# A change to a kernel

A Trainium2 kernel in Tile for eight cores. Each change is traced through the code before it is run; then its result is given, and at the end why.

## The inputs

From the reference program:

~~~python
D_MODEL = 1024
BATCH = 1
SEQ = 2048
DEPTH = 1
ATTN_HEADS = 8
ATTN_KV_HEADS = 2
ATTN_HEAD_DIM = 64
WINDOW = 128
DN_HEADS = 4
DN_KEY_DIM = 128
DN_VALUE_DIM = 128
CONV_WIDTH = 4
CHUNK = 64
D_FF = 4 * D_MODEL
LN_EPS = 1e-5
RMS_EPS = 1e-6
DEEPNORM_ALPHA = (2 * DEPTH) ** 0.25
DEEPNORM_BETA = (8 * DEPTH) ** -0.25
ATTN_Q_W = ATTN_HEADS * ATTN_HEAD_DIM
ATTN_KV_W = ATTN_KV_HEADS * ATTN_HEAD_DIM
DN_QK_W = DN_HEADS * DN_KEY_DIM
DN_V_W = DN_HEADS * DN_VALUE_DIM
DN_CONV_W = 2 * DN_QK_W + DN_V_W
GATE_W = 2 * D_MODEL
SPLIT_POINTS = (
    ATTN_Q_W,
    ATTN_Q_W + ATTN_KV_W,
    ATTN_Q_W + 2 * ATTN_KV_W,
    ATTN_Q_W + 2 * ATTN_KV_W + DN_CONV_W,
    ATTN_Q_W + 2 * ATTN_KV_W + DN_CONV_W + DN_V_W,
    ATTN_Q_W + 2 * ATTN_KV_W + DN_CONV_W + DN_V_W + DN_HEADS,
    ATTN_Q_W + 2 * ATTN_KV_W + DN_CONV_W + DN_V_W + 2 * DN_HEADS,
)
IN_WIDTH = ATTN_Q_W + 2 * ATTN_KV_W + DN_CONV_W + DN_V_W + 2 * DN_HEADS + GATE_W
~~~

The reference program's inputs, by name, type and shape, before any split over the cores:

~~~text
x: bfloat16 [1, 2048, 1024]
w_in: bfloat16 [1, 1024, 4872]
conv_w: bfloat16 [1, 4, 1536]
attn_sinks: bfloat16 [1, 8]
dn_a_log: bfloat16 [1, 4]
dn_dt_bias: bfloat16 [1, 4]
dn_norm_w: bfloat16 [1, 128]
w_attn_out: bfloat16 [1, 512, 1024]
w_dn_out: bfloat16 [1, 512, 1024]
w_out: bfloat16 [1, 1024, 1024]
ln1_g: bfloat16 [1, 1024]
ln1_b: bfloat16 [1, 1024]
w_up: bfloat16 [1, 1024, 4096]
w_down: bfloat16 [1, 4096, 1024]
ln2_g: bfloat16 [1, 1024]
ln2_b: bfloat16 [1, 1024]
~~~

## The kernel

This version passes the check below. Parts that the changes do not touch are left out, as marked.

~~~python
import numpy as np
import ml_dtypes
import concourse.bass as bass
from concourse import mybir
from concourse.kernels.custom_comms.mesh import tile_mesh_allgather_device
from concourse.libnrt import PhysicalAddress, get_dma_mask_from_physical, logical_to_physical_core_id
BF = mybir.dt.bfloat16
F32 = mybir.dt.float32
I32 = mybir.dt.int32
AF = mybir.ActivationFunctionType
ALU = mybir.AluOpType
AX = mybir.AxisListType
ALPHA = 2.0 ** 0.25
GROUPS = [list(range(8))]
LEVELS = [1, 2, 4, 8, 16, 32, 64]
def input_shard_spec():
    return {}
def _consts():
    r = np.arange(128)[:, None]
    c = np.arange(128)[None, :]
    cols = []
    cols.append((r <= c).astype(np.float32))
    cols.append((r > c).astype(np.float32))
    for b in LEVELS:
        same = (r // (2 * b)) == (c // (2 * b))
# ... lines 26 to 30 left out
def kernel(tc, ins, outs):
    nc = tc.nc
    V, S, T, G = nc.vector, nc.scalar, nc.tensor, nc.gpsimd
# ... lines 34 to 43 left out
    with ExitStack() as es:
        cst = es.enter_context(tc.tile_pool(name="cst", bufs=1))
        wp = es.enter_context(tc.tile_pool(name="wp", bufs=7))
        pp = es.enter_context(tc.tile_pool(name="pp", bufs=2, space=bass.MemoryType.PSUM))
        def ps(shape, dt=F32, tag="c"):
            return pp.tile(shape, dt, name="ps" + tag, tag=tag, bufs=4 if tag == "c" else 2)
        def wload(src, k, n, split=0):
            w = wp.tile([128, 4096], BF, name="wch", tag="w")
            wv = w[:, : k * n].rearrange("p (k n) -> p k n", k=k)
            if split:
                for c in range(split):
                    nn = n // split
                    nc.sync.dma_start(out=wv[:, :, c * nn:(c + 1) * nn], in_=src[:, :, c * nn:(c + 1) * nn])
            else:
                nc.sync.dma_start(out=wv, in_=src)
            return wv
        cpool = es.enter_context(ExitStack())
        xown = cst.tile([128, 2, 1024], BF, name="xown")
        mix = cpool.enter_context(tc.tile_pool(name="mix", bufs=1))
        tmp = cpool.enter_context(tc.tile_pool(name="tmp", bufs=3))
        every = mix.tile([128, 8, 1024], BF, name="every")
        def b2(name, shape=(128, 1024)):
            return tmp.tile(list(shape), BF, name=name, tag="b2", bufs=5)
        def q2(name, shape=(128, 1024)):
            return tmp.tile(list(shape), BF, name=name, tag="q2", bufs=3)
        def p1(name, shape):
            return tmp.tile(list(shape), BF, name=name, tag="p1", bufs=3)
        xh = b2("xh")
        cw = mix.tile([48, 128], BF, name="cw")
        wba = mix.tile([128, 8, 8], BF, name="wba")
        sm = mix.tile([128, 4 + 4 + 8 + 128], BF, name="sm")
        xr = x_d[bass.ds(pid * 256, 256), :].rearrange("(t p) d -> p t d", p=128)
        nc.scalar.dma_start(out=cw[:], in_=ins["conv_w"][0].rearrange("k (t p) -> (k t) p", p=128))
        nc.sync.dma_start(out=xown[:, 0, :], in_=xr[:, 0, :])
        nc.scalar.dma_start(out=wba[:], in_=win_d[:, :, 2816:2824])
        nc.sync.dma_start(out=xown[:, 1, :], in_=xr[:, 1, :])
        nc.sync.dma_start(out=xh[:], in_=x_d[bass.ds(((pid + 7) % 8) * 256 + 128, 128), :])
        nc.scalar.dma_start(out=sm[:, 0:4], in_=ins["dn_a_log"][0].partition_broadcast(128))
# ... lines 82 to 84 left out
        ctab = cst.tile([128, cn.shape[1]], BF, name="ctab")
        cd = nc.inline_tensor(cn, name="ctab_const")
        nc.sync.dma_start(out=ctab[:], in_=cd[:, :])
        wv_ = wload(win_d[:, :, 1792:2304], 8, 512)
        wg = [None] * 4
        def load_gate(ci):
            wg[ci] = wload(win_d[:, :, 2824 + ci * 512:2824 + (ci + 1) * 512], 8, 512)
        wq = wload(win_d[:, :, 768:1280], 8, 512)
        nc.sync.dma_start(out=sm[:, 8:16], in_=ins["attn_sinks"][0].partition_broadcast(128))
        nc.sync.dma_start(out=sm[:, 16:144], in_=ins["dn_norm_w"][0].partition_broadcast(128))
        wkv = wload(win_d[:, :, 512:768], 8, 256)
        waq = wp.tile([128, 8, 4, 2, 64], BF, name="waq", tag="w")
        for gg in (0, 1):
            for k in range(8):
                nc.sync.dma_start(out=waq[:, k, :, gg, :], in_=win_d[:, k, gg * 256:(gg + 1) * 256].rearrange("p (j d) -> p j d", j=4))
        wz = wload(win_d[:, :, 2304:2816], 8, 512)
        load_gate(2)
        load_gate(3)
        load_gate(0)
        load_gate(1)
        wao = wload(wao_d, 4, 1024)
        lnw = cst.tile([128, 2, 1024], BF, name="lnw")
        for i, nme in enumerate(("ln1_g", "ln1_b")):
            nc.sync.dma_start(out=lnw[:, i, :], in_=ins[nme][0].partition_broadcast(128))
        wdn = wload(wdn_d, 4, 1024)
        wo = [wload(wo_d[:, :, hf * 512:(hf + 1) * 512], 8, 512) for hf in (0, 1)]
        U = ctab[:, 0:128]
        SL = ctab[:, 128:256]
        LM = [ctab[:, 256 + 128 * i:384 + 128 * i] for i in range(7)]
        bm1 = ctab[:, 256 + 896:256 + 896 + 256]
        ones = cst.tile([128, 128], BF, name="ones")
        V.memset(ones[:], 1.0)
        ident = cst.tile([128, 128], BF, name="ident")
        G.memset(ident[:], 0.0)
        G.affine_select(out=ident[:], in_=ident[:], compare_op=ALU.not_equal, fill=1.0, base=0,
                        pattern=[[-1, 128]], channel_multiplier=1)
        ftab = cst.tile([128, 8], F32, name="ftab")
        V.memset(ftab[:], 1.0)
        V.memset(ftab[:, 0:1], 0.0)
        flag = cst.tile([128, 1], F32, name="flag")
        V.tensor_copy(out=flag[:], in_=ftab[:, bass.ds(pid, 1)])
# ... lines 126 to 128 left out
        epsT = cst.tile([128, 1], F32, name="epsT")
        V.memset(epsT[:], 1e-5 / ALPHA ** 2)
        warm = cst.tile([128, 1], F32, name="warm")
        p = ps([128, 48], BF)
        T.transpose(p[:], cw[:], ident[0:48, 0:48])
        cwT = mix.tile([128, 48], F32, name="cwT")
        V.tensor_copy(out=cwT[:], in_=p[:])
        def diag(tile_i, j):
            return every[:, 0:4, :].rearrange("p a b -> p (a b)").rearrange("p (n s) -> p n s", s=128)[:, (tile_i - 4) * 4 + j, :]
        def mk_diag(ti):
            G.tensor_tensor(out=every[:, 0:4, :].rearrange("p a b -> p (a b)").rearrange("p (n s) -> p n s", s=128)[
                :, (ti - 4) * 4:(ti - 4) * 4 + 4, :], in0=ident[:].unsqueeze(1).to_broadcast([128, 4, 128]),
                in1=cwT[:].rearrange("p (j t) -> p j t", j=4)[:, :, ti:ti + 1].to_broadcast([128, 4, 128]), op=ALU.mult)
        for ti in range(4, 12):
            mk_diag(ti)
        xT = mix.tile([128, 8, 384], BF, name="xT")
        for t in (0, 1):
            p = ps([128, 8, 128], BF)
            for k in range(8):
                T.transpose(p[:, k, :], xown[:, t, k * 128:(k + 1) * 128], ident[:])
            V.tensor_copy(out=xT[:, 0:4, 128 + t * 128:256 + t * 128], in_=p[:, 0:4])
            S.copy(out=xT[:, 4:8, 128 + t * 128:256 + t * 128], in_=p[:, 4:8])
        p = ps([128, 8, 128], BF)
        for k in range(8):
            T.transpose(p[:, k, :], xh[:, k * 128:(k + 1) * 128], ident[:])
        V.tensor_scalar(out=xT[:, :, 0:128], in0=p[:], scalar1=flag[:], scalar2=None, op0=ALU.mult)
        p = ps([128, 512], tag="f")
        for i in range(6):
            T.matmul(p[:], lhsT=ones[:], rhs=xown[:, 1, 0:512], start=True, stop=True)
        ea = mix.tile([128, 4], F32, name="ea")
        S.activation(out=ea[:], in_=sm[:, 0:4], func=AF.Exp)
        p = ps([128, 2, 8])
        for t in (0, 1):
            for k in range(8):
                T.matmul(p[:, t, :], lhsT=xT[:, k, 128 + t * 128:256 + t * 128], rhs=wba[:, k, :],
                         start=(k == 0), stop=(k == 7))
        sp = mix.tile([128, 8], F32, name="sp")
        V.tensor_tensor(out=sp[:].rearrange("p (h t) -> p t h", t=2), in0=p[:, :, 4:8],
                        in1=sm[:, 4:8].unsqueeze(1).to_broadcast([128, 2, 4]), op=ALU.add)
        S.activation(out=sp[:], in_=sp[:], func=AF.Softplus)
        bt = mix.tile([128, 8], F32, name="bt")
        S.activation(out=bt[:].rearrange("p (h t) -> p t h", t=2), in_=p[:, :, 0:4], func=AF.Tanh, scale=0.5)
        beta = mix.tile([128, 8], F32, name="beta")
        V.tensor_scalar(out=beta[:], in0=bt[:], scalar1=0.5, scalar2=0.5, op0=ALU.mult, op1=ALU.add)
        beta2 = mix.tile([128, 8], F32, name="beta2")
        V.tensor_scalar(out=beta2[:], in0=bt[:], scalar1=0.25, scalar2=0.25, op0=ALU.mult, op1=ALU.add)
        g = mix.tile([128, 8], F32, name="g")
        V.scalar_tensor_tensor(out=g[:].rearrange("p (h t) -> p h t", t=2),
                               in0=sp[:].rearrange("p (h t) -> p h t", t=2), scalar=-1.0,
                               in1=ea[:].unsqueeze(2).to_broadcast([128, 4, 2]), op0=ALU.mult, op1=ALU.mult)
        ghl = mix.tile([128, 2, 8], BF, name="ghl")
        V.tensor_copy(out=ghl[:, 0, :], in_=g[:])
        V.tensor_tensor(out=ghl[:, 1, :], in0=g[:], in1=ghl[:, 0, :], op=ALU.subtract)
        p = ps([128, 24])
        for i, lt in enumerate((U, SL, ones[:])):
            for j in (0, 1):
                T.matmul(p[:, i * 8:(i + 1) * 8], lhsT=lt, rhs=ghl[:, j, :], start=(j == 0), stop=(j == 1))
        ex = mix.tile([128, 24], F32, name="ex")
        S.activation(out=ex[:], in_=p[:], func=AF.Exp)
        def bc(a):
            return a.unsqueeze(2).to_broadcast([128, 8, 128])
        def v4(a):
            return a.rearrange("p (u s) -> p u s", u=4)
        gS = tmp.tile([128, 2, 1024], BF, name="gS", tag="g4", bufs=1)
        dm = b2("dm")
        for hf in (0, 1):
            sl = slice(hf * 512, (hf + 1) * 512)
            for j in (0, 1):
                V.tensor_tensor(out=v4(gS[:, j, sl]), in0=SL.unsqueeze(1).to_broadcast([128, 4, 128]),
                                in1=ghl[:, j, hf * 4:hf * 4 + 4].unsqueeze(2).to_broadcast([128, 4, 128]), op=ALU.mult)
            p = ps([128, 512], tag="a")
            for j in (0, 1):
                T.matmul(p[:], lhsT=U, rhs=gS[:, j, sl], start=(j == 0), stop=(j == 1))
            S.activation(out=dm[:, sl], in_=p[:], func=AF.Exp)
        def conv_pe(w, wcol, tile_i, dst, tag, tag2):
            p = ps([128, 259], tag=tag)
            for k in range(8):
                T.matmul(p[:], lhsT=w[:, k, wcol:wcol + 128], rhs=xT[:, k, 125:384],
                         start=(k == 0), stop=(k == 7))
            raw = tmp.tile([128, 260], BF, name="raw")
            (S.copy if tile_i % 2 else V.tensor_copy)(out=raw[:, 0:259], in_=p[:])
            p = ps([128, 256], tag=tag2)
            for j in range(4):
                T.matmul(p[:], lhsT=diag(tile_i, j), rhs=raw[:, j:j + 256], start=(j == 0), stop=(j == 3))
            th = tmp.tile([128, 256], F32, name="th", bufs=2)
            S.activation(out=th[:], in_=p[:], func=AF.Tanh, scale=0.5)
            V.scalar_tensor_tensor(out=dst, in0=th[:], scalar=1.0, in1=p[:], op0=ALU.add, op1=ALU.mult)
        def conv_tile(w, wcol, tile_i, dst):
            p = ps([128, 259], tag="f")
            for k in range(8):
                T.matmul(p[:], lhsT=w[:, k, wcol:wcol + 128], rhs=xT[:, k, 125:384],
                         start=(k == 0), stop=(k == 7))
            acc = tmp.tile([128, 256], F32, name="acc", bufs=2)
            S.activation(out=acc[:], in_=p[:, 3:259], func=AF.Copy, scale=cwT[:, 36 + tile_i:37 + tile_i])
            for j in (0, 1, 2):
                V.scalar_tensor_tensor(out=acc[:], in0=p[:, j:j + 256], scalar=cwT[:, j * 12 + tile_i:j * 12 + tile_i + 1],
                                       in1=acc[:], op0=ALU.mult, op1=ALU.add)
            th = tmp.tile([128, 256], F32, name="th", bufs=2)
            S.activation(out=th[:], in_=acc[:], func=AF.Tanh, scale=0.5)
            V.scalar_tensor_tensor(out=dst, in0=th[:], scalar=1.0, in1=acc[:], op0=ALU.add, op1=ALU.mult)
        def rsqrt(dst, x, pool):
            n = x.shape[1]
            i0 = pool.tile([128, n], I32, name="rq_i")
            y = pool.tile([128, n], F32, name="rq_y")
            q = pool.tile([128, n], F32, name="rq_q")
            V.tensor_scalar(out=i0[:], in0=x.bitcast(I32), scalar1=1, scalar2=None, op0=ALU.logical_shift_right)
            V.tensor_scalar(out=y[:].bitcast(I32), in0=i0[:], scalar1=-1.0, scalar2=float(0x5F3759DF),
                            op0=ALU.mult, op1=ALU.add)
            for it in range(2):
                V.tensor_tensor(out=q[:], in0=y[:], in1=y[:], op=ALU.mult)
                V.scalar_tensor_tensor(out=q[:], in0=q[:], scalar=-0.5, in1=x, op0=ALU.mult, op1=ALU.mult)
                V.scalar_tensor_tensor(out=dst if it else y[:], in0=q[:], scalar=1.5, in1=y[:], op0=ALU.add, op1=ALU.mult)
        def ssq_tok(raw, dst, scalar, mul, al, eng):
            sq = al("sq")
            p = ps([128, 8])
            for h in range(4):
                rv = raw[:, h * 256:(h + 1) * 256]
                eng.tensor_tensor(out=sq[:, h * 256:(h + 1) * 256], in0=rv, in1=rv, op=ALU.mult)
                for t in (0, 1):
                    u = h * 2 + t
                    T.matmul(p[:, u:u + 1], lhsT=un(sq, u), rhs=ones[:, 0:1], start=True, stop=True)
            V.tensor_scalar(out=dst, in0=p[:], scalar1=scalar, scalar2=mul, op0=ALU.add, op1=ALU.mult)
        def un(a, u):
            return a[:, u * 128:(u + 1) * 128]
        kT = mix.tile([128, 1024], BF, name="kT")
        for h in range(4):
            conv_pe(wk, h * 128, 4 + h, kT[:, h * 256:(h + 1) * 256], "f", "c")
        kss = mix.tile([128, 8], F32, name="kss")
        ssq_tok(kT, kss[:], 4e-6, 1.0, b2, V)
        br2 = mix.tile([128, 8], F32, name="br2")
        V.reciprocal(out=br2[:], in_=kss[:])
        V.tensor_tensor(out=br2[:], in0=br2[:], in1=beta[:], op=ALU.mult)
        beg = mix.tile([128, 8], F32, name="beg")
        V.tensor_tensor(out=beg[:], in0=br2[:], in1=ex[:, 0:8], op=ALU.mult)
        A = b2("A")
        for hf in (0, 1):
# ... lines 265 to 273 left out
        R = mix.tile([128, 8, 2, 128], BF, name="R")
        kdec = mix.tile([128, 1024], BF, name="kdec")
# ... lines 276 to 279 left out
        S.copy(out=ktv[:].rearrange("p (u s) -> p u s", u=8), in_=p[:])
        idb = ident[:].unsqueeze(1).to_broadcast([128, 4, 128])
        def t1(name):
            return tmp.tile([128, 512], BF, name=name, tag="t1", bufs=10)
        TT = {}
        Tm, Tt = [None, None], [None, None]
        HF = (0, 1)
        for li, b in enumerate(LEVELS):
            am, W, P_, nTt, nTm = [0, 0], [0, 0], [0, 0], [0, 0], [None, None]
            for hf in HF:
                am[hf] = tmp.tile([128, 512], BF, name="am", tag="am", bufs=6)
# ... lines 291 to 293 left out
            if li == 0:
                for hf in HF:
# ... lines 296 to 298 left out
                    nTt[hf] = t1("Tt")
                    V.tensor_tensor(out=v4(nTt[hf][:]), in0=idb, in1=v4(p[:]), op=ALU.subtract)
                    nTm[hf] = t1("Tm")
                    V.tensor_tensor(out=v4(nTm[hf][:]), in0=idb, in1=v4(am[hf][:]), op=ALU.subtract)
            else:
                for hf in HF:
                    p = ps([128, 512])
                    for i in range(4):
                        T.matmul(un(p, i), lhsT=un(am[hf], i), rhs=un(Tt[hf], i), start=True, stop=True)
                    W[hf] = t1("W")
                    V.tensor_tensor(out=v4(W[hf][:]), in0=idb, in1=v4(p[:]), op=ALU.subtract)
                for hf in HF:
                    p = ps([128, 512])
                    for i in range(4):
                        T.matmul(un(p, i), lhsT=un(Tm[hf], i), rhs=un(W[hf], i), start=True, stop=True)
                    nTt[hf] = t1("Tt")
                    S.copy(out=nTt[hf][:], in_=p[:])
                    if li < 6:
                        p = ps([128, 512])
                        for i in range(4):
                            T.matmul(un(p, i), lhsT=un(W[hf], i), rhs=un(Tm[hf], i), start=True, stop=True)
                        nTm[hf] = t1("Tm")
                        (V.tensor_copy if hf else S.copy)(out=nTm[hf][:], in_=p[:])
            Tm, Tt = nTm, nTt
        TT = {0: Tt[0], 1: Tt[1]}
        br = mix.tile([128, 8], F32, name="br")
        rsqrt(br[:], kss[:], mix)
        V.tensor_tensor(out=br[:], in0=br[:], in1=beta2[:], op=ALU.mult)
        vT = b2("vT")
        for h in range(4):
            conv_pe(wv_, h * 128, 8 + h, vT[:, h * 256:(h + 1) * 256], "f", "f")
        def Ttu(u):
            return un(TT[u // 4], u % 4)
        G.tensor_tensor(out=R[:, :, 1, :], in0=ktv[:].rearrange("p (u s) -> p u s", u=8), in1=bc(beg[:]), op=ALU.mult)
        G.tensor_tensor(out=kdec[:].rearrange("p (u s) -> p u s", u=8), in0=ktv[:].rearrange("p (u s) -> p u s", u=8),
                        in1=bc(ex[:, 8:16]), op=ALU.mult)
        for hf in (0, 1):
            p = ps([128, 4, 128], BF, tag="a")
            for i in range(4):
                T.transpose(p[:, i, :], un(vT, hf * 4 + i), ident[:])
            V.tensor_tensor(out=R[:, hf * 4:hf * 4 + 4, 0, :], in0=p[:],
                            in1=br[:, hf * 4:hf * 4 + 4].unsqueeze(2).to_broadcast([128, 4, 128]), op=ALU.mult)
        EI = b2("EI")
        G.tensor_tensor(out=EI[:].rearrange("p (u s) -> p u s", u=8), in0=ident[:].unsqueeze(1).to_broadcast([128, 8, 128]),
                        in1=bc(ex[:, 16:24]), op=ALU.mult)
        uw = mix.tile([128, 8, 256], BF, name="uw")
        for up in range(4):
            p = ps([128, 2, 256])
            for i in (0, 1):
                u = up * 2 + i
                T.matmul(p[:, i, :], lhsT=Ttu(u), rhs=R[:, u].rearrange("p a b -> p (a b)"), start=True, stop=True)
            V.tensor_scalar(out=uw[:, up * 2:up * 2 + 2, 128:256], in0=p[:, :, 128:256], scalar1=-1.0, scalar2=None, op0=ALU.mult)
            S.copy(out=uw[:, up * 2:up * 2 + 2, 0:128], in_=p[:, :, 0:128])
        MT = mix.tile([128, 1024], BF, name="MT")
        MB0 = mix.tile([128, 4, 256], BF, name="MB0")
        for hf in (0, 1):
# ... lines 355 to 367 left out
        pay = mix.tile([128, 1024], BF, name="pay")
# ... lines 369 to 378 left out
        tg = mix.tile([128, 16, 256], BF, name="tg")
        ma = tg[:, 0:8, :]
        def gate_chunk(ci):
            w = wg[ci]
            for pr in (0, 1):
                p = ps([128, 2, 256], tag="f")
                for i in (0, 1):
                    c = (pr * 2 + i) * 128
                    for k in range(8):
                        T.matmul(p[:, i, :], lhsT=w[:, k, c:c + 128], rhs=xT[:, k, 128:384], start=(k == 0), stop=(k == 7))
                S.activation(out=tg[:, ci * 4 + pr * 2:ci * 4 + pr * 2 + 2, :], in_=p[:], func=AF.Tanh, scale=0.5)
        nwT = mix.tile([128, 1024], BF, name="nwT")
        for hf in (0, 1):
            p = ps([128, 512])
            for i in range(4):
                u = hf * 4 + i
                T.matmul(un(p, i), lhsT=R[:, u, 1, :], rhs=Ttu(u), start=True, stop=True)
            S.activation(out=nwT[:, hf * 512:(hf + 1) * 512], in_=p[:], func=AF.Copy, scale=-1.0)
        qT = q2("qT")
        for h in range(4):
            conv_tile(wq, h * 128, h, qT[:, h * 256:(h + 1) * 256])
        eqo = mix.tile([128, 8], F32, name="eqo")
        ssq_tok(qT, eqo[:], 4e-6, 128 * 128e-6, q2, G)
        dmT = q2("dmT")
        for hf in (0, 1):
            p = ps([128, 512])
            for i in range(4):
                u = hf * 4 + i
                for j in (0, 1):
                    T.matmul(un(p, i), lhsT=un(gS[:, j], u), rhs=U, start=(j == 0), stop=(j == 1))
            S.activation(out=dmT[:, hf * 512:(hf + 1) * 512], in_=p[:], func=AF.Exp)
        G.affine_select(out=dmT[:].rearrange("p (u s) -> p u s", u=8), in_=dmT[:].rearrange("p (u s) -> p u s", u=8),
                        compare_op=ALU.is_ge, fill=0.0, base=0, pattern=[[0, 8], [1, 128]], channel_multiplier=-1)
        aT = mix.tile([128, 1024], BF, name="aT")
        for hf in (0, 1):
            sl = slice(hf * 512, (hf + 1) * 512)
            p = ps([128, 512])
            for i in range(4):
                u = hf * 4 + i
                T.matmul(un(p, i), lhsT=un(kT, u), rhs=un(qT, u), start=True, stop=True)
            V.tensor_tensor(out=aT[:, sl], in0=p[:], in1=dmT[:, sl], op=ALU.mult)
        gb = tmp.tile([128, 2, 1024], BF, name="gb", tag="g4", bufs=1)
        for j in (0, 1):
            G.tensor_copy(out=gb[:, j].rearrange("p (u s) -> p u s", u=8), in_=bc(ghl[:, j, :]))
        eGb = q2("eGb")
        qgT = mix.tile([128, 1024], BF, name="qgT")
        for hf in (0, 1):
            sl = slice(hf * 512, (hf + 1) * 512)
            p = ps([128, 512])
            for i in range(4):
                u = hf * 4 + i
                for j in (0, 1):
                    T.matmul(un(p, i), lhsT=un(gb[:, j], u), rhs=U, start=(j == 0), stop=(j == 1))
            S.activation(out=eGb[:, sl], in_=p[:], func=AF.Exp)
            V.tensor_tensor(out=qgT[:, sl], in0=qT[:, sl], in1=eGb[:, sl], op=ALU.mult)
        aqT = mix.tile([128, 4, 256], BF, name="aqT")
        for j in range(4):
            p = ps([128, 256], tag="f")
            for k in range(8):
                lt = waq[:, k, j].rearrange("p g d -> p (g d)")
                T.matmul(p[:], lhsT=lt, rhs=xT[:, k, 128:384], start=(k == 0), stop=(k == 7))
            S.copy(out=aqT[:, j, :], in_=p[:])
        akT = mix.tile([128, 384], BF, name="akT")
        p = ps([128, 384], tag="f")
        for k in range(8):
            T.matmul(p[:], lhsT=wkv[:, k, 0:128], rhs=xT[:, k, :], start=(k == 0), stop=(k == 7))
        S.copy(out=akT[:], in_=p[:])
        av = mix.tile([128, 3, 128], BF, name="av")
        p = ps([128, 3, 128], tag="f")
        for t in range(3):
            for k in range(8):
                T.matmul(p[:, t, :], lhsT=xT[:, k, t * 128:(t + 1) * 128], rhs=wkv[:, k, 128:256],
                         start=(k == 0), stop=(k == 7))
        S.copy(out=av[:], in_=p[:])
        bm0 = mix.tile([128, 256], BF, name="bm0")
        nbig = mix.tile([128, 1], F32, name="nbig")
        G.tensor_scalar(out=nbig[:], in0=flag[:], scalar1=1e30, scalar2=-1e30, op0=ALU.mult, op1=ALU.add)
        G.tensor_copy(out=bm0[:], in_=bm1)
        G.tensor_scalar(out=bm0[:, 0:128], in0=bm1[:, 0:128], scalar1=nbig[:], scalar2=None, op0=ALU.min)
        sink = mix.tile([128, 8], F32, name="sink")
        G.tensor_copy(out=sink[:], in_=sm[:, 8:16])
        oaT = mix.tile([128, 4, 256], BF, name="oaT")
        for t in (0, 1):
            bmk = bm0[:] if t == 0 else bm1
            oa = tmp.tile([128, 512], BF, name="oa", bufs=2)
            for gg in (0, 1):
                hs = slice(gg * 4, gg * 4 + 4)
                mx = tmp.tile([128, 4], F32, name="mx", bufs=2)
                sb = []
# ... lines 468 to 475 left out
                nm = tmp.tile([128, 4], F32, name="nm", bufs=2)
                V.scalar_tensor_tensor(out=nm[:], in0=mx[:], scalar=0.125, in1=sink[:, hs], op0=ALU.mult, op1=ALU.max)
                V.tensor_scalar(out=nm[:], in0=nm[:], scalar1=-1.0, scalar2=None, op0=ALU.mult)
                rs = tmp.tile([128, 4], F32, name="rs", bufs=2)
                P = tmp.tile([128, 4, 256], BF, name="P", bufs=2)
# ... lines 481 to 483 left out
                esk = tmp.tile([128, 4], F32, name="esk", bufs=2)
# ... lines 485 to 493 left out
                pT = tmp.tile([128, 2, 4, 128], BF, name="pT", bufs=2)
# ... lines 495 to 500 left out
                V.tensor_tensor(out=oa[:, gg * 256:(gg + 1) * 256].rearrange("p (h d) -> p h d", h=4), in0=p[:],
                                in1=rs[:].unsqueeze(2).to_broadcast([128, 4, 64]), op=ALU.mult)
            p = ps([128, 4, 128], BF, tag="a")
            for i in range(4):
                T.transpose(p[:, i, :], oa[:, i * 128:(i + 1) * 128], ident[:])
            S.copy(out=oaT[:, :, t * 128:(t + 1) * 128], in_=p[:])
        zsw = mix.tile([128, 2, 512], BF, name="zsw")
        nwb = mix.tile([128, 128], F32, name="nwb")
        G.tensor_scalar(out=nwb[:], in0=sm[:, 16:144], scalar1=0.5 * 128.0 ** 0.5, scalar2=None, op0=ALU.mult)
        for t in (0, 1):
# ... lines 511 to 513 left out
            zt = tmp.tile([128, 512], F32, name="zt", tag="zt", bufs=1)
            S.activation(out=zt[:], in_=p[:], func=AF.Tanh, scale=0.5)
            V.scalar_tensor_tensor(out=zt[:], in0=zt[:], scalar=1.0, in1=p[:], op0=ALU.add, op1=ALU.mult)
            G.tensor_tensor(out=zsw[:, t].rearrange("p (h d) -> p h d", h=4), in0=zt[:].rearrange("p (h d) -> p h d", h=4),
                            in1=nwb[:].unsqueeze(1).to_broadcast([128, 4, 128]), op=ALU.mult)
        gate_chunk(2)
        gate_chunk(3)
        gate_chunk(0)
        gate_chunk(1)
        for cp in range(4):
            p = ps([128, 2, 256], tag="a")
            for i in (0, 1):
                for k in range(4):
                    T.matmul(p[:, i, :], lhsT=wao[:, k, (cp * 2 + i) * 128:(cp * 2 + i + 1) * 128], rhs=oaT[:, k, :],
                             start=(k == 0), stop=(k == 3))
            V.scalar_tensor_tensor(out=ma[:, cp * 2:cp * 2 + 2, :], in0=tg[:, cp * 2:cp * 2 + 2, :], scalar=1.0, in1=p[:],
                                   op0=ALU.add, op1=ALU.mult)
        post = tc.high_priority()
        post.__enter__()
        def ev(j, h0, n, w):
            return every[:, j].rearrange("p (h w d) -> p h w d", h=4, w=2)[:, h0:h0 + n, w, :]
        for j in range(1, 7):
            for hp in (0, 1):
                p = ps([128, 2, 128])
                T.matmul(p[:], lhsT=ident[:], rhs=ev(j, hp * 2, 2, 1), start=True, stop=False)
                for i in (0, 1):
                    h = hp * 2 + i
                    T.matmul(p[:, i, :], lhsT=ev(j, h, 1, 0)[:, 0, :], rhs=ev(j - 1, h, 1, 1)[:, 0, :],
                             start=False, stop=(i == 1))
                (S.copy if hp else V.tensor_copy)(out=ev(j, hp * 2, 2, 1), in_=p[:])
        S0 = mix.tile([128, 4, 128], BF, name="S0")
        V.tensor_scalar(out=S0[:], in0=every[:, bass.ds((pid + 7) % 8, 1), :].rearrange(
            "p a (h w d) -> p (a h) w d", h=4, w=2)[:, :, 1, :], scalar1=flag[:], scalar2=None, op0=ALU.mult)
        S1 = mix.tile([128, 4, 128], BF, name="S1")
        p = ps([128, 4, 128])
        for h in range(4):
            T.matmul(p[:, h, :], lhsT=un(MT, h * 2), rhs=S0[:, h, :], start=True, stop=False)
            T.matmul(p[:, h, :], lhsT=ident[:], rhs=MB0[:, h, 0:128], start=False, stop=True)
        S.copy(out=S1[:], in_=p[:])
        ogT = mix.tile([128, 4, 256], BF, name="ogT")
        x1 = cst.tile([128, 2, 1024], BF, name="x1")
        x1T = cst.tile([128, 8, 256], BF, name="x1T")
        mT = mix.tile([128, 8, 256], BF, name="mT")
        def layer_norm(zp, fin, gb_, dst, lp):
            n = len(zp)
            st = lp.tile([128, 3, 6], F32, name="bst", bufs=2)
            for i, (a, lo, hi) in enumerate(zp):
                V.bn_stats(out=st[:, i, :], in_=a)
            mv = lp.tile([128, 2], F32, name="mv", bufs=2)
            V.bn_aggr(out=mv[:], in_=st[:, 0:n, :].rearrange("p a b -> p (a b)"))
            rstd = lp.tile([128, 1], F32, name="rstd", bufs=2)
            S.activation(out=rstd[:], in_=mv[:, 1:2], func=AF.Sqrt, bias=epsT[:])
            V.reciprocal(out=rstd[:], in_=rstd[:])
            nmr = lp.tile([128, 1], F32, name="nmr", bufs=2)
            V.scalar_tensor_tensor(out=nmr[:], in0=mv[:, 0:1], scalar=-1.0, in1=rstd[:], op0=ALU.mult, op1=ALU.mult)
            for a, lo, hi, eng in fin:
                xn = lp.tile([128, 512], BF, name="xn", bufs=2 if lp is tmp else 4)
                xv = xn[:, 0:hi - lo]
                if eng == "S":
                    S.activation(out=xv, in_=a, func=AF.Identity, scale=rstd[:], bias=nmr[:])
                else:
                    V.tensor_scalar(out=xv, in0=a, scalar1=mv[:, 0:1], scalar2=rstd[:], op0=ALU.subtract, op1=ALU.mult)
                V.tensor_tensor(out=xv, in0=xv, in1=gb_[:, 0, lo:hi], op=ALU.mult)
                V.tensor_tensor(out=dst[:, lo:hi], in0=xv, in1=gb_[:, 1, lo:hi], op=ALU.add)
        def o_stage(t, Sx):
            vn = p1("vn", (128, 4, 128))
            p = ps([128, 4, 128])
            for h in range(4):
                u = h * 2 + t
                T.matmul(p[:, h, :], lhsT=un(nwT, u), rhs=Sx[:, h, :], start=True, stop=False)
                T.matmul(p[:, h, :], lhsT=Ttu(u), rhs=R[:, u, 0, :], start=False, stop=True)
            V.tensor_copy(out=vn[:], in_=p[:])
            p = ps([128, 4, 128])
            for h in range(4):
                u = h * 2 + t
                T.matmul(p[:, h, :], lhsT=un(qgT, u), rhs=Sx[:, h, :], start=True, stop=False)
                T.matmul(p[:, h, :], lhsT=un(aT, u), rhs=vn[:, h, :], start=False, stop=True)
            return p
        def rms_stage(ops):
            ssq = tmp.tile([128, 8], F32, name="ssq", bufs=1)
            junk = tmp.tile([128, 128], BF, name="junk", bufs=1)
            for t in (0, 1):
                for h in range(4):
                    S.activation(out=junk[:], in_=ops[t][:, h, :], func=AF.Square, accum_out=ssq[:, h * 2 + t:h * 2 + t + 1])
            V.tensor_tensor(out=ssq[:], in0=ssq[:], in1=eqo[:], op=ALU.add)
            rso = tmp.tile([128, 8], F32, name="rso", bufs=1)
            rsqrt(rso[:], ssq[:], tmp)
            for t in (0, 1):
                og = p1("og", (128, 512))
                for h in range(4):
                    V.scalar_tensor_tensor(out=og[:, h * 128:(h + 1) * 128], in0=ops[t][:, h, :],
                                           scalar=rso[:, h * 2 + t:h * 2 + t + 1],
                                           in1=zsw[:, t, h * 128:(h + 1) * 128], op0=ALU.mult, op1=ALU.mult)
                p = ps([128, 4, 128], BF)
                for h in range(4):
                    T.transpose(p[:, h, :], og[:, h * 128:(h + 1) * 128], ident[:])
                S.activation(out=ogT[:, :, t * 128:(t + 1) * 128], in_=p[:], func=AF.Copy, scale=0.5 / ALPHA)
        def merge_stage(t):
            tk = slice(t * 128, (t + 1) * 128)
            for hf in (0, 1):
                p = ps([128, 4, 128], tag="f")
                for i in range(4):
                    c = hf * 4 + i
                    for k in range(4):
                        T.matmul(p[:, i, :], lhsT=wdn[:, k, c * 128:(c + 1) * 128], rhs=ogT[:, k, tk],
                                 start=(k == 0), stop=(k == 3))
                mb = p1("mb", (128, 4, 128))
                V.scalar_tensor_tensor(out=mb[:], in0=tg[:, 8 + hf * 4:12 + hf * 4, tk], scalar=1.0, in1=p[:],
                                       op0=ALU.add, op1=ALU.mult)
                V.tensor_tensor(out=mT[:, hf * 4:hf * 4 + 4, tk], in0=mb[:], in1=ma[:, hf * 4:hf * 4 + 4, tk], op=ALU.add)
        def ln_stage(t):
            tk = slice(t * 128, (t + 1) * 128)
            zp = []
            for hf in (0, 1):
                p = ps([128, 512])
                for k in range(8):
                    T.matmul(p[:], lhsT=mT[:, k, tk], rhs=wo[hf][:, k, :], start=(k == 0), stop=False)
                T.matmul(p[:], lhsT=ident[:], rhs=xown[:, t, hf * 512:(hf + 1) * 512], start=False, stop=True)
                zp.append((p[:], hf * 512, (hf + 1) * 512))
            layer_norm(zp, [zp[0] + ("S",), zp[1] + ("V",)], lnw, x1[:, t, :], tmp)
            p = ps([128, 8, 128], BF, tag="a")
            for k in range(8):
                T.transpose(p[:, k, :], x1[:, t, k * 128:(k + 1) * 128], ident[:])
            S.copy(out=x1T[:, 0:4, tk], in_=p[:, 0:4])
            V.tensor_copy(out=x1T[:, 4:8, tk], in_=p[:, 4:8])
        o0 = o_stage(0, S0)
        o1 = o_stage(1, S1)
        rms_stage((o0, o1))
        merge_stage(0)
        merge_stage(1)
        S.activation(out=warm[:], in_=mT[:, 0, 128:129], func=AF.Sqrt, scale=0.0, bias=epsT[:])
        ln_stage(0)
        ln_stage(1)
        post.__exit__(None, None, None)
        cpool.close()
        ff = es.enter_context(tc.tile_pool(name="ff", bufs=1, reuse_waits="tile"))
        ftmp = es.enter_context(tc.tile_pool(name="ftmp", bufs=2, reuse_waits="tile"))
        hT = ff.tile([128, 32, 256], BF, name="hT")
        RA = ALPHA ** -0.5
# ... lines 653 to 655 left out
        lnw2 = ff.tile([128, 2, 1024], BF, name="lnw2")
# ... lines 657 to 659 left out
        for c in range(8):
            w = ff.tile([128, 4, 1024], BF, name="wd%d" % c)
            nc.sync.dma_start(out=w[:], in_=wdown_d[:, c * 4:(c + 1) * 4, :])
            wd.append(w)
        def relu2(p, dst):
            r = ftmp.tile([128, 512], BF, name="r")
            rv = r[:].rearrange("p (a b) -> p a b", a=dst.shape[1])
            S.activation(out=rv, in_=p[:], func=AF.Relu, scale=RA)
            V.tensor_tensor(out=dst, in0=rv, in1=rv, op=ALU.mult)
        SPL = 3
# ... lines 670 to 686 left out
        outb = ff.tile([128, 2, 1024], BF, name="outb")
        def send(t, pieces):
            evs = [ff.tile([128, 8, hi - lo], BF, name="ev%d_%d" % (t, lo)) for lo, hi in pieces]
            for ev, (lo, hi) in zip(evs, pieces):
                with tc.collective(replica_groups=GROUPS, shared_outs=[ev[:]], sems=1, stream=("o", t, lo),
                                   alternate_barrier_sems=True) as cc:
                    for arm in tc.SwitchCoreId([mybir.EngineType.Pool], n=256):
                        r = arm.logical % 8
# ... lines 695 to 697 left out
                        total = sum(bin(get_dma_mask_from_physical(
                            logical_to_physical_core_id(arm.logical - r + q, arm.node_id_4, trn_type="TRN2"),
                            root)).count("1") for q in range(8))
                        cc.remote_dma(ev[:, r, :], outb[:, t, lo:hi], remote_sem=cc.sems[0], pid=pa.pnc,
                                      routing_id=pa.rid, dma_engine_mask=mask)
                        if r == 0:
                            cc.wait_inc(cc.sems[0], total, acquire=[ev[:]])
                nc.sync.dma_start(out=out[0].rearrange("(r t p) d -> t p r d", t=2, p=128)[t][:, :, lo:hi], in_=ev[:],
                                  cond=(pid == 0))
        for t in (0, 1):
            zp = []
            for lo, hi in ((0, 512), (512, 768), (768, 1024)):
                p = ps([128, 512])
                pv = p[:, 0:hi - lo]
                for k in range(32):
                    T.matmul(pv, lhsT=hT[:, k, t * 128:(t + 1) * 128], rhs=wd[k // 4][:, k % 4, lo:hi],
                             start=(k == 0), stop=(k == 31))
                    if k == 0:
                        T.matmul(pv, lhsT=ident[:], rhs=x1[:, t, lo:hi], start=False, stop=False)
                zp.append((pv, lo, hi))
            z0 = zp[0][0]
            fin = [(z0[:, 0:256], 0, 256, "V"), (z0[:, 256:512], 256, 512, "S"), zp[1] + ("S",), zp[2] + ("V",)]
            layer_norm(zp, fin, lnw2, outb[:, t, :], ftmp)
            send(t, ((0, 512), (512, 1024)) if t else ((0, 1024),))
~~~

## The check

Each version is built for the chip and then run in the instruction-level simulator with its race detector on. The run must end, and the outputs must be finite and agree with the reference within bounds. A version can fail by a data race, a semaphore race, a deadlock, NaN or inf, wrong values, a read of memory that it has not written, or a refusal by the build. The simulator fills memory that was never written with NaN and refuses most reads of bytes that still belong to an earlier tile. Tile gives a tile its slot at its first write; tiles of one tag take their slots in the order in which the code first writes them, while other ready work may be reordered; a deadlock over slots is found when the kernel is built.

## Change 1, to the kernel above

~~~diff
--- before.py
+++ after.py
@@ -89,7 +89,9 @@
         wg = [None] * 4
         def load_gate(ci):
             wg[ci] = wload(win_d[:, :, 2824 + ci * 512:2824 + (ci + 1) * 512], 8, 512)
+        load_gate(2)
         wq = wload(win_d[:, :, 768:1280], 8, 512)
+        load_gate(3)
         nc.sync.dma_start(out=sm[:, 8:16], in_=ins["attn_sinks"][0].partition_broadcast(128))
         nc.sync.dma_start(out=sm[:, 16:144], in_=ins["dn_norm_w"][0].partition_broadcast(128))
         wkv = wload(win_d[:, :, 512:768], 8, 256)
@@ -98,8 +100,6 @@
             for k in range(8):
                 nc.sync.dma_start(out=waq[:, k, :, gg, :], in_=win_d[:, k, gg * 256:(gg + 1) * 256].rearrange("p (j d) -> p j d", j=4))
         wz = wload(win_d[:, :, 2304:2816], 8, 512)
-        load_gate(2)
-        load_gate(3)
         load_gate(0)
         load_gate(1)
         wao = wload(wao_d, 4, 1024)
@@ -152,9 +152,6 @@
         for k in range(8):
             T.transpose(p[:, k, :], xh[:, k * 128:(k + 1) * 128], ident[:])
         V.tensor_scalar(out=xT[:, :, 0:128], in0=p[:], scalar1=flag[:], scalar2=None, op0=ALU.mult)
-        p = ps([128, 512], tag="f")
-        for i in range(6):
-            T.matmul(p[:], lhsT=ones[:], rhs=xown[:, 1, 0:512], start=True, stop=True)
         ea = mix.tile([128, 4], F32, name="ea")
         S.activation(out=ea[:], in_=sm[:, 0:4], func=AF.Exp)
         p = ps([128, 2, 8])
@@ -189,16 +186,14 @@
             return a.unsqueeze(2).to_broadcast([128, 8, 128])
         def v4(a):
             return a.rearrange("p (u s) -> p u s", u=4)
-        gS = tmp.tile([128, 2, 1024], BF, name="gS", tag="g4", bufs=1)
+        gS = tmp.tile([128, 1024], BF, name="gS", tag="g2", bufs=2)
         dm = b2("dm")
         for hf in (0, 1):
             sl = slice(hf * 512, (hf + 1) * 512)
-            for j in (0, 1):
-                V.tensor_tensor(out=v4(gS[:, j, sl]), in0=SL.unsqueeze(1).to_broadcast([128, 4, 128]),
-                                in1=ghl[:, j, hf * 4:hf * 4 + 4].unsqueeze(2).to_broadcast([128, 4, 128]), op=ALU.mult)
+            V.tensor_tensor(out=v4(gS[:, sl]), in0=SL.unsqueeze(1).to_broadcast([128, 4, 128]),
+                            in1=ghl[:, 0, hf * 4:hf * 4 + 4].unsqueeze(2).to_broadcast([128, 4, 128]), op=ALU.mult)
             p = ps([128, 512], tag="a")
-            for j in (0, 1):
-                T.matmul(p[:], lhsT=U, rhs=gS[:, j, sl], start=(j == 0), stop=(j == 1))
+            T.matmul(p[:], lhsT=U, rhs=gS[:, sl], start=True, stop=True)
             S.activation(out=dm[:, sl], in_=p[:], func=AF.Exp)
         def conv_pe(w, wcol, tile_i, dst, tag, tag2):
             p = ps([128, 259], tag=tag)
@@ -206,7 +201,7 @@
                 T.matmul(p[:], lhsT=w[:, k, wcol:wcol + 128], rhs=xT[:, k, 125:384],
                          start=(k == 0), stop=(k == 7))
             raw = tmp.tile([128, 260], BF, name="raw")
-            (S.copy if tile_i % 2 else V.tensor_copy)(out=raw[:, 0:259], in_=p[:])
+            (S.copy if tile_i % 2 or tile_i >= 8 else V.tensor_copy)(out=raw[:, 0:259], in_=p[:])
             p = ps([128, 256], tag=tag2)
             for j in range(4):
                 T.matmul(p[:], lhsT=diag(tile_i, j), rhs=raw[:, j:j + 256], start=(j == 0), stop=(j == 3))
@@ -214,7 +209,7 @@
             S.activation(out=th[:], in_=p[:], func=AF.Tanh, scale=0.5)
             V.scalar_tensor_tensor(out=dst, in0=th[:], scalar=1.0, in1=p[:], op0=ALU.add, op1=ALU.mult)
         def conv_tile(w, wcol, tile_i, dst):
-            p = ps([128, 259], tag="f")
+            p = ps([128, 259], tag="a")
             for k in range(8):
                 T.matmul(p[:], lhsT=w[:, k, wcol:wcol + 128], rhs=xT[:, k, 125:384],
                          start=(k == 0), stop=(k == 7))
@@ -318,7 +313,7 @@
                         for i in range(4):
                             T.matmul(un(p, i), lhsT=un(W[hf], i), rhs=un(Tm[hf], i), start=True, stop=True)
                         nTm[hf] = t1("Tm")
-                        (V.tensor_copy if hf else S.copy)(out=nTm[hf][:], in_=p[:])
+                        (S.copy if hf else V.tensor_copy)(out=nTm[hf][:], in_=p[:])
             Tm, Tt = nTm, nTt
         TT = {0: Tt[0], 1: Tt[1]}
         br = mix.tile([128, 8], F32, name="br")
@@ -326,7 +321,7 @@
         V.tensor_tensor(out=br[:], in0=br[:], in1=beta2[:], op=ALU.mult)
         vT = b2("vT")
         for h in range(4):
-            conv_pe(wv_, h * 128, 8 + h, vT[:, h * 256:(h + 1) * 256], "f", "f")
+            conv_pe(wv_, h * 128, 8 + h, vT[:, h * 256:(h + 1) * 256], "a", "a")
         def Ttu(u):
             return un(TT[u // 4], u % 4)
         G.tensor_tensor(out=R[:, :, 1, :], in0=ktv[:].rearrange("p (u s) -> p u s", u=8), in1=bc(beg[:]), op=ALU.mult)
@@ -404,8 +399,7 @@
             p = ps([128, 512])
             for i in range(4):
                 u = hf * 4 + i
-                for j in (0, 1):
-                    T.matmul(un(p, i), lhsT=un(gS[:, j], u), rhs=U, start=(j == 0), stop=(j == 1))
+                T.matmul(un(p, i), lhsT=un(gS, u), rhs=U, start=True, stop=True)
             S.activation(out=dmT[:, hf * 512:(hf + 1) * 512], in_=p[:], func=AF.Exp)
         G.affine_select(out=dmT[:].rearrange("p (u s) -> p u s", u=8), in_=dmT[:].rearrange("p (u s) -> p u s", u=8),
                         compare_op=ALU.is_ge, fill=0.0, base=0, pattern=[[0, 8], [1, 128]], channel_multiplier=-1)
@@ -417,9 +411,8 @@
                 u = hf * 4 + i
                 T.matmul(un(p, i), lhsT=un(kT, u), rhs=un(qT, u), start=True, stop=True)
             V.tensor_tensor(out=aT[:, sl], in0=p[:], in1=dmT[:, sl], op=ALU.mult)
-        gb = tmp.tile([128, 2, 1024], BF, name="gb", tag="g4", bufs=1)
-        for j in (0, 1):
-            G.tensor_copy(out=gb[:, j].rearrange("p (u s) -> p u s", u=8), in_=bc(ghl[:, j, :]))
+        gb = tmp.tile([128, 1024], BF, name="gb", tag="g2", bufs=2)
+        G.tensor_copy(out=gb[:].rearrange("p (u s) -> p u s", u=8), in_=bc(ghl[:, 0, :]))
         eGb = q2("eGb")
         qgT = mix.tile([128, 1024], BF, name="qgT")
         for hf in (0, 1):
@@ -427,24 +420,23 @@
             p = ps([128, 512])
             for i in range(4):
                 u = hf * 4 + i
-                for j in (0, 1):
-                    T.matmul(un(p, i), lhsT=un(gb[:, j], u), rhs=U, start=(j == 0), stop=(j == 1))
+                T.matmul(un(p, i), lhsT=un(gb, u), rhs=U, start=True, stop=True)
             S.activation(out=eGb[:, sl], in_=p[:], func=AF.Exp)
             V.tensor_tensor(out=qgT[:, sl], in0=qT[:, sl], in1=eGb[:, sl], op=ALU.mult)
         aqT = mix.tile([128, 4, 256], BF, name="aqT")
         for j in range(4):
-            p = ps([128, 256], tag="f")
+            p = ps([128, 256], tag="a")
             for k in range(8):
                 lt = waq[:, k, j].rearrange("p g d -> p (g d)")
                 T.matmul(p[:], lhsT=lt, rhs=xT[:, k, 128:384], start=(k == 0), stop=(k == 7))
             S.copy(out=aqT[:, j, :], in_=p[:])
         akT = mix.tile([128, 384], BF, name="akT")
-        p = ps([128, 384], tag="f")
+        p = ps([128, 384], tag="a")
         for k in range(8):
             T.matmul(p[:], lhsT=wkv[:, k, 0:128], rhs=xT[:, k, :], start=(k == 0), stop=(k == 7))
         S.copy(out=akT[:], in_=p[:])
         av = mix.tile([128, 3, 128], BF, name="av")
-        p = ps([128, 3, 128], tag="f")
+        p = ps([128, 3, 128], tag="a")
         for t in range(3):
             for k in range(8):
                 T.matmul(p[:, t, :], lhsT=xT[:, k, t * 128:(t + 1) * 128], rhs=wkv[:, k, 128:256],
@@ -520,14 +512,17 @@
         gate_chunk(3)
         gate_chunk(0)
         gate_chunk(1)
-        for cp in range(4):
-            p = ps([128, 2, 256], tag="a")
-            for i in (0, 1):
-                for k in range(4):
-                    T.matmul(p[:, i, :], lhsT=wao[:, k, (cp * 2 + i) * 128:(cp * 2 + i + 1) * 128], rhs=oaT[:, k, :],
-                             start=(k == 0), stop=(k == 3))
-            V.scalar_tensor_tensor(out=ma[:, cp * 2:cp * 2 + 2, :], in0=tg[:, cp * 2:cp * 2 + 2, :], scalar=1.0, in1=p[:],
-                                   op0=ALU.add, op1=ALU.mult)
+        for t in (0, 1):
+            tk = slice(t * 128, (t + 1) * 128)
+            for hf in (0, 1):
+                p = ps([128, 4, 128], tag="a")
+                for i in range(4):
+                    c = hf * 4 + i
+                    for k in range(4):
+                        T.matmul(p[:, i, :], lhsT=wao[:, k, c * 128:(c + 1) * 128], rhs=oaT[:, k, tk],
+                                 start=(k == 0), stop=(k == 3))
+                V.scalar_tensor_tensor(out=ma[:, hf * 4:hf * 4 + 4, tk], in0=tg[:, hf * 4:hf * 4 + 4, tk], scalar=1.0,
+                                       in1=p[:], op0=ALU.add, op1=ALU.mult)
         post = tc.high_priority()
         post.__enter__()
         def ev(j, h0, n, w):
@@ -567,7 +562,7 @@
             nmr = lp.tile([128, 1], F32, name="nmr", bufs=2)
             V.scalar_tensor_tensor(out=nmr[:], in0=mv[:, 0:1], scalar=-1.0, in1=rstd[:], op0=ALU.mult, op1=ALU.mult)
             for a, lo, hi, eng in fin:
-                xn = lp.tile([128, 512], BF, name="xn", bufs=2 if lp is tmp else 4)
+                xn = lp.tile([128, 512], BF, name="xn", bufs=2)
                 xv = xn[:, 0:hi - lo]
                 if eng == "S":
                     S.activation(out=xv, in_=a, func=AF.Identity, scale=rstd[:], bias=nmr[:])
@@ -640,9 +635,9 @@
         o1 = o_stage(1, S1)
         rms_stage((o0, o1))
         merge_stage(0)
+        S.activation(out=warm[:], in_=mT[:, 0, 0:1], func=AF.Sqrt, scale=0.0, bias=epsT[:])
+        ln_stage(0)
         merge_stage(1)
-        S.activation(out=warm[:], in_=mT[:, 0, 128:129], func=AF.Sqrt, scale=0.0, bias=epsT[:])
-        ln_stage(0)
         ln_stage(1)
         post.__exit__(None, None, None)
         cpool.close()
@@ -709,11 +704,16 @@
             for lo, hi in ((0, 512), (512, 768), (768, 1024)):
                 p = ps([128, 512])
                 pv = p[:, 0:hi - lo]
+                dv = t == 0 or lo == 0
                 for k in range(32):
                     T.matmul(pv, lhsT=hT[:, k, t * 128:(t + 1) * 128], rhs=wd[k // 4][:, k % 4, lo:hi],
                              start=(k == 0), stop=(k == 31))
-                    if k == 0:
+                    if k == 0 and not dv:
                         T.matmul(pv, lhsT=ident[:], rhs=x1[:, t, lo:hi], start=False, stop=False)
+                if dv:
+                    z = ftmp.tile([128, 512], F32, name="z", bufs=2)
+                    V.tensor_tensor(out=z[:, 0:hi - lo], in0=pv, in1=x1[:, t, lo:hi], op=ALU.add)
+                    pv = z[:, 0:hi - lo]
                 zp.append((pv, lo, hi))
             z0 = zp[0][0]
             fin = [(z0[:, 0:256], 0, 256, "V"), (z0[:, 256:512], 256, 512, "S"), zp[1] + ("S",), zp[2] + ("V",)]
~~~

### Trace

1. Inventory of the diff, in order.
- `load_gate(2)`, `load_gate(3)`: moved ahead in the load order; pool `wp`, tag "w", 7 slots.
- Six matmuls on `ones` and `xown[:, 1]`: removed, with one tag "f" allocation.
- `gS`: `[128, 2, 1024]` becomes `[128, 1024]`, tag "g4" bufs 1 becomes "g2" bufs 2; the low half of `ghl` is dropped from `dm`.
- `conv_pe`: the copy of `raw` goes to ScalarE for tiles 8 to 11.
- `conv_tile`, the v convolutions, `aqT`, `akT`, `av`: PSUM tag "f" becomes "a".
- `nTm` copies: engines swapped between halves.
- `dmT`, `gb`, `eGb`: single-term matmuls on `gS` and `gb`.
- `ma`: loop by token half instead of channel pair.
- `xn`: bufs 2 everywhere.
- `warm`, `ln_stage(0)`: placed before `merge_stage(1)`.
- Final loop: new tile `z`, `[128, 512]` F32, tag "z", bufs 2, in `ftmp`.

2. Weight slots. Can the new order starve? `wk` is loaded in unprinted lines, presumably before `wv_`. With it first, the seven slots go to wk, wv_, gate 2, wq, gate 3, wkv, waq. Then wz, gate 0, gate 1, wao, wdn and the two `wo` need released slots. wz can take wk's, since the k convolutions read no later weight, and gate 0 can take wv_'s. If gate 1 takes gate 2's slot, it waits for `gate_chunk(2)`, which reads only `xT` and gate 2. The rest follow from wq, gate 3, wkv and waq, whose readers come before the `wao` product. No reader of a held weight takes data from a weight loaded behind it; the readers of gates 2 and 3 come after the wz product in PSUM tag "f", and wz can take wk's slot, so no cycle appears here.

3. Removed warm-up matmuls. Their PSUM tile had no reader, and `ones` and `xown` are still written by `V.memset(ones[:], 1.0)` and the two `xown` loads. No increment or wait in the printed code hangs on them.

4. `gS` and `gb`. Space: 4096 bytes per partition before in one slot, two slots of 2048 now, so equal. Every use is updated: `un(gS, u)` slices columns up to 1024 and `v4(gS[:, sl])` is 4 by 128. `gb` is written whole by one GpSimd copy from `ghl[:, 0, :]` (SBUF to SBUF) before its matmuls. Two slots let both tiles live at once.

5. Dropping the low half. Does it change values? `ghl[:, 0, :]` is g rounded to bf16, a relative error near 2^-9 per term, so the exponents in `dm`, `dmT` and `eGb` shift by under half a percent of their size. The decays in `ex` still sum both halves. The bounds of the check are not printed. Large error would need a large exponent, where the exponential of a negative sum is already small. This stays a minor risk.

6. PSUM tags. Tags c, f and a hold 4, 2 and 2 banks, 8 in all. The moved tiles are at most `[128, 3, 128]` F32 (1536 bytes) or `[128, 259]` (1036 bytes), within the 2 KiB bank. In the v convolutions the first "a" tile is released after `raw` is copied and the second after the final multiply; neither release needs a later "a" tile. `conv_tile`, `aqT`, `akT` and `av` each drain one tile with reads that need no other "a" tile.

7. `raw` and `nTm`. ScalarE and VectorE may both read PSUM and write SBUF, so the swapped copies are legal, and the written bytes are the same.

8. `ma` by token half. At t = 0, hf = 0 the product reads `oaT[:, k, 0:128]` and writes `p` as `[128, 4, 128]`. The vector op reads `tg[:, 0:4, 0:128]` and writes the same bytes in place. The last trip, t = 1, hf = 1, covers `4:8` and `128:256`. The four trips tile `[8, 256]` once, and each output element is aligned with its own input. Each group of four k steps finishes before the next starts in the same bank, so the clearing of written bits by its first matmul harms no open group.

9. `warm`. It now reads `mT[:, 0, 0:1]`. `merge_stage(0)` writes `mT[:, 0:4, 0:128]` first, so the byte is written. `ln_stage(0)` reads `mT[:, k, 0:128]`, also complete after both halves of `merge_stage(0)`.

10. `xn` with two buffers. Each `xn` is written, multiplied and added to `dst` inside one trip, so the third waits for an earlier trip's add, which depends on nothing later. Closed.

11. Operands of the new add. `in0=pv` is PSUM F32, `in1=x1[:, t, lo:hi]` is SBUF bf16, output SBUF F32. The Trainium skill page on PSUM allows VectorE at most one tensor input from PSUM; there is one here. `x1` is written by `ln_stage`. The accumulation for `dv` starts at k = 0 and stops at k = 31. `ftmp` gains 2 × 2048 bytes for `z` and loses 2 × 1024 for `xn`: 2 KiB net, and the whole total cannot be formed.

12. How many `z` tiles are alive at t = 0? `dv = t == 0 or lo == 0` is true on all three trips. Trip lo = 0 writes z(0) into slot one and appends it to `zp`. Trip lo = 512 writes z(1) into slot two. Trip lo = 768 calls for z(2), with bufs = 2, so its first write needs z(0) or z(1) released.

13. When is z(0) released? After all its accessors. Those are `V.bn_stats(out=st[:, i, :], in_=a)` and, through `z0[:, 0:256]` and `z0[:, 256:512]`, two normalising ops in `fin`. The first of these uses `mv` and `rstd`, the second `rstd` and `nmr`. z(1) is read likewise by `zp[1] + ("S",)`.

14. Can those ops run before z(2) is written? `mv` comes from `V.bn_aggr(out=mv[:], in_=st[:, 0:n, :]...)` with n = 3. It reads `st[:, 2, :]`, written by `bn_stats` on z(2), and `rstd` and `nmr` derive from `mv`. So z(2)'s write waits for z(0) or z(1) to be released; either release waits for `fin`; `fin` waits for `bn_aggr`; that waits for `bn_stats` of z(2), which waits for z(2)'s write.

15. Could reordering escape? The `bn_stats` of z(0) and z(1) may go early, but the `fin` reads cannot, because they are data-dependent. PSUM does not enter the cycle: the "c" bank of trip three merely stays full. At t = 1 only lo = 0 makes a `z`, and it is first written after z(2) in the same tag, so it frees nothing. No schedule breaks the loop.

16. Weighing. The numeric change in step 5 is possible but mild, and would show only in a run that ends. The slot cycle of steps 12 to 14 is certain on every order and stands at build time, since three `z` tiles must be alive together in a tag of two. Left-out lines, among them parts of `_consts` and `send`, do not touch `z` as printed. The forecast is a deadlock over the slots of tag "z" at t = 0, found when the kernel is built.

Verdict before the run: it deadlocks (chance of passing: 3 in 100).

### Result

The version deadlocked.

~~~text
concourse.bass_interp.DeadlockException: Deadlock detected!
Tile z_2483 (needed by I-2484, InstTensorTensor from kernel.py::715) is waiting for a slot of tag 'z' (without tag= or offset=, a tile's tag is its name) of pool 'ftmp' (bufs=2); all of that tag's slots are held by z_2413, z_2448.
If the tiles on a line above must be live at the same time, raise bufs= for their tag or give some of them another tag.
Core 0, ins I-2488, InstBNStats from kernel.py::556 deadlocked waiting for instruction I-2484, InstTensorTensor from kernel.py::715 to complete in instruction I-2488
Core 0, ins I-2490, InstBNStatsAggregate from kernel.py::558 deadlocked waiting for instruction I-2488, InstBNStats from kernel.py::556 to complete in instruction I-2490
Core 0, ins I-2492, InstActivation from kernel.py::560 deadlocked waiting for instruction I-2490, InstBNStatsAggregate from kernel.py::558 to complete in instruction I-2492
Core 0, ins I-2493, InstReciprocal from kernel.py::561 deadlocked waiting for instruction I-2492, InstActivation from kernel.py::560 to complete in instruction I-2493
Core 0, ins I-2495, InstTensorScalarPtr from kernel.py::563 deadlocked waiting for instruction I-2490, InstBNStatsAggregate from kernel.py::558 to complete in instruction I-2495
Core 0, ins I-2495, InstTensorScalarPtr from kernel.py::563 deadlocked waiting for instruction I-2493, InstReciprocal from kernel.py::561 to complete in instruction I-2495
Core 0, ins I-2497, InstTensorScalarPtr from kernel.py::570 deadlocked waiting for instruction I-2493, InstReciprocal from kernel.py::561 to complete in instruction I-2497
Core 0, ins I-2497, InstTensorScalarPtr from kernel.py::570 deadlocked waiting for instruction I-2490, InstBNStatsAggregate from kernel.py::558 to complete in instruction I-2497
Core 0, ins I-2498, InstTensorTensor from kernel.py::571 deadlocked waiting for instruction I-2497, InstTensorScalarPtr from kernel.py::570 to complete in instruction I-2498
[cut]
~~~

## Trying a fix

Steps 12 to 14 of the trace found this fault. The message names z_2483, written by I-2484, waiting on tag z of ftmp (bufs=2), held by z_2413 and z_2448; I-2488, the BNStats, heads the chain to the normalising ops I-2495 and I-2497. Three slots are needed.

~~~diff
--- before.py
+++ after.py
@@ -712,5 +712,5 @@
                         T.matmul(pv, lhsT=ident[:], rhs=x1[:, t, lo:hi], start=False, stop=False)
                 if dv:
-                    z = ftmp.tile([128, 512], F32, name="z", bufs=2)
+                    z = ftmp.tile([128, 512], F32, name="z", bufs=3)
                     V.tensor_tensor(out=z[:, 0:hi - lo], in0=pv, in1=x1[:, t, lo:hi], op=ALU.add)
                     pv = z[:, 0:hi - lo]
~~~

With three slots, all three z tiles of t = 0 can be written before bn_aggr, after which the fin reads release them; the one z of t = 1 waits only for such a release. The tag grows from 4096 to 6144 bytes per partition. Space is the main risk, with the dropped low half of ghl as a smaller one for values. Chance of passing: 82 in 100.

The patched version passed the check.

The run confirms that three slots let all of `z` live at t = 0 and that `ff` and `ftmp` still fit with 2048 more bytes per partition. The patch cures the fault and keeps every part of the change; it gives up only that space. The other hunks passed together, so none is proven alone. The patched version was not run on a chip. One name in the try was wrong: I-2495, from line 563, is the `scalar_tensor_tensor` that writes `nmr`; of the two instructions named, only I-2497, from line 570, is a normalising op.

## Why change 1 failed

The deciding rule is the one the check states: Tile gives a tile its slot at its first write, so tiles that must be live together need as many slots in their tag. Before the change `pv` stayed in PSUM: three `ps([128, 512])` tiles of tag "c", which has `bufs=4`, so all three could live until the reads in `fin`.

On a chip. The build stops while the instructions are being ordered, so no program exists and nothing reaches a chip.

The trace in hindsight. Steps 12 to 14 decided it and hold. Recounted for the failing version: `z` at two slots adds 4096 bytes and `xn` in `ftmp` drops 2048, net 2 KiB; the patched version makes that net 4 KiB. `gS` and `gb` stay at 4096 in total.

Step 2 assumed where `wk` is loaded, in left-out lines; the patched version has the same load order, and it builds. Step 5 left the dropped low half of `ghl` as a minor risk: the patched version keeps that drop and meets the bounds. The moved PSUM tags, the token-half `ma` loop and the earlier `ln_stage(0)` also stand in it.

To carry over. When tiles of one tag are kept for a later step, count how many must be written before the first of them can be released, and compare that with the `bufs` of the tag. Copying PSUM results into a new pool tile moves that count to the new tag.
